# A change to a kernel

A Trainium2 kernel in raw Bass. Each change is traced through the code before it is run; then its result is given, and at the end why.

## The inputs

From the reference program:

~~~python
D_MODEL = 1024
BATCH = 1
SEQ = 1024
DEPTH = 1
DEC_BATCH = 8
DEC_SEQ = 1
PAST_LEN = 512
PAGE_SIZE = 128
D_MIX = D_MODEL
D_GROUP = D_MIX // 4
HEAD_DIM = D_GROUP // 4
H_FOX = D_GROUP // HEAD_DIM
H_NSA = D_GROUP // HEAD_DIM
G_NSA = 2
H_MEM = D_GROUP // HEAD_DIM
D_FOX = H_FOX * HEAD_DIM
D_NSA = H_NSA * HEAD_DIM
D_POOL = D_GROUP
D_MEMX = H_MEM * HEAD_DIM
KV_NSA = G_NSA * HEAD_DIM
POOL_WINDOWS = (2, 4, 8, 16)
N_POOL_GROUPS = len(POOL_WINDOWS)
POOL_GW = D_POOL // N_POOL_GROUPS
POOL_BUF = max(POOL_WINDOWS) - 1
N_MEM = 256
NSA_BLOCK = 64
NSA_TOPN = 16
NSA_WINDOW = 512
NSA_CMP_HID = 256
Q_BLOCK = 128
FGT_BIAS_MEAN = 3.0
RMS_EPS = 1e-6
NEG_INF = -1e30
FORCE_SCORE = 1e4
D_IN = 3 * D_FOX + H_FOX + D_NSA + 6 * KV_NSA + 3 * H_NSA + D_POOL + D_MEMX + D_MIX
kernel_name = "hymba_fox_nsa_pool_decoder_step"
F32 = jnp.float32
_drawn_inputs = setup_inputs
def setup_inputs(seed: int = 0) -> dict:
    key = jax.random.key(seed)
    k = jax.random.split(key, 24)
    n_pages = PAST_LEN // PAGE_SIZE
    n_used = DEC_BATCH * n_pages
    n_phys = n_used + max(1, n_used // 4)
    w_buf = min(NSA_WINDOW, PAST_LEN)
    def nrm(kk, shape, s=1.0):
        return s * jax.random.normal(kk, shape, F32)
    return {
        "x_prompt": nrm(k[0], (BATCH, SEQ, D_MODEL)),
        "x_sample": nrm(k[1], (DEC_BATCH, DEC_SEQ, D_MODEL)),
        "cache_fox_kv": nrm(k[2], (DEPTH, n_phys, PAGE_SIZE, 2, H_FOX, HEAD_DIM)),
        "cache_fox_lf": jax.nn.log_sigmoid(FGT_BIAS_MEAN + nrm(k[3], (DEPTH, n_phys, PAGE_SIZE, H_FOX))),
        "cache_nsa_kv": nrm(k[4], (DEPTH, n_phys, PAGE_SIZE, 4, G_NSA, HEAD_DIM)),
        "state_nsa_win": nrm(k[5], (DEPTH, DEC_BATCH, w_buf, 2, G_NSA, HEAD_DIM)),
        "state_pool": nrm(k[6], (DEPTH, DEC_BATCH, POOL_BUF, D_POOL)),
        "cache_mem_kv": nrm(k[7], (DEPTH, DEC_BATCH, N_MEM, 2, H_MEM, HEAD_DIM)),
        "page_table": jax.random.permutation(k[8], n_phys)[:n_used].reshape(DEC_BATCH, n_pages).astype(jnp.int32),
        "mem_prompt": nrm(k[9], (BATCH, N_MEM, D_MODEL)),
        "norm_g": 1.0 + nrm(k[10], (DEPTH, D_MODEL), 0.05),
        "w_in": nrm(k[11], (DEPTH, D_MODEL, D_IN), D_MODEL ** -0.5),
        "b_fgt": FGT_BIAS_MEAN + nrm(k[12], (DEPTH, H_FOX), 0.5),
        "nsa_pe": nrm(k[13], (DEPTH, 2, NSA_BLOCK, HEAD_DIM), 0.1),
        "nsa_w1": nrm(k[14], (DEPTH, 2, NSA_BLOCK * HEAD_DIM, NSA_CMP_HID), (NSA_BLOCK * HEAD_DIM) ** -0.5),
        "nsa_w2": nrm(k[15], (DEPTH, 2, NSA_CMP_HID, HEAD_DIM), (NSA_CMP_HID / 2.0) ** -0.5),
        "pool_w": nrm(k[16], (DEPTH, N_POOL_GROUPS, POOL_GW, POOL_GW), POOL_GW ** -0.5),
        "pool_scale": 1.0 + nrm(k[17], (DEPTH, D_POOL), 0.1),
        "w_mem_kv": nrm(k[18], (DEPTH, D_MODEL, 2 * D_MEMX), D_MODEL ** -0.5),
        "w_out": nrm(k[19], (DEPTH, D_MIX, D_MODEL), D_MIX ** -0.5),
        "final_g": 1.0 + nrm(k[20], (D_MODEL,), 0.05),
    }
def setup_inputs(seed=0):
    import zlib
    import numpy as np
    out = dict(_drawn_inputs(seed))
    spreads = {}
    factors = {'cache_fox_lf': 4.847, 'nsa_pe': 4.883}
    for name, (base, spread) in spreads.items():
        noise = np.random.default_rng([zlib.crc32(name.encode()), seed]).standard_normal(out[name].shape)
        drawn = base * np.exp(spread * noise) if base else spread * noise
        out[name] = jnp.asarray(drawn.astype(out[name].dtype))
    for name, factor in factors.items():
        out[name] = (out[name] * factor).astype(out[name].dtype)
    return out
~~~

## The kernel

This version passes the check below. Parts that the changes do not touch are left out, as marked.

~~~python
from contextlib import ExitStack
import concourse.bass as bass
from concourse import mybir
F32 = mybir.dt.float32
F32R = mybir.dt.float32r
BF16 = mybir.dt.bfloat16
I32 = mybir.dt.int32
ALU = mybir.AluOpType
ACT = mybir.ActivationFunctionType
AX = mybir.AxisListType
P = 128
D = 1024
# ... lines 13 to 58 left out
MEM_U, FOX_U, NSA_U = attention_units()
UNITS = MEM_U + FOX_U + NSA_U
WIN_U = next(u for u in range(len(UNITS)) if UNITS[u][0] == "win" and UNITS[u][2] >= WIN_T)
NSA_0 = len(MEM_U) + len(FOX_U)
FOX_0 = len(MEM_U)
G0 = [0]
for _u in UNITS:
    G0.append(G0[-1] + 2 * ((_u[4] + 3) // 4))
def groups(u):
    nk = UNITS[u][4]
    cuts = (0, nk) if nk <= 4 else (0, (nk + 1) // 2, nk)
    parts = [(e, c, d - c) for e in range(2) for c, d in zip(cuts, cuts[1:])]
    return [(G0[u] + n, *part) for n, part in enumerate(parts)]
STEPS = [("item", 0), ("item", 1), ("item", 2), ("item", 3), ("part", 0), ("item", 4), ("item", 5), ("part", 1),
         ("item", 6), ("part", 2), ("item", 7), ("part", 3), ("item", 8), ("part", 4), ("item", 9), ("take", 0),
         ("part", 5), ("item", 10), ("take", 1), ("project", 2), ("pe", 0), ("pair", 0), ("pair", 1), ("take", 2),
         ("project", 3), ("pair", 2), ("pair", 3), ("take", 3), ("project", 4), ("natural", 3), ("take", 4),
         ("project", 5), ("natural", 4), ("take", 5), ("project", 6), ("pair", 4), ("pair", 5), ("take", 6),
         ("project", 7), ("natural", 6), ("take", 7), ("first", 0), ("natural", 7), ("project", 8), ("take", 8),
         ("attend", 0),
         ("chunk", 27), ("gates", 0), ("pair", 6), ("chunk", 28), ("chunk", 29), ("take", 9),
         ("chunk", 30), ("natural", 9), ("forget", 0), ("forget", 1), ("chunk", 31), ("chunk", 32), ("take", 10),
         ("chunk", 33), ("natural", 10), ("chunk", 34), ("chunk", 35), ("take", 11),
         ("chunk", 36), ("first", 1), ("pair", 7), ("chunk", 37), ("chunk", 38), ("take", 12), ("attend", 1),
         ("project", 13), ("natural", 2), ("natural", 5), ("take", 13), ("gather", 0),
         ("project", 14), ("natural", 13), ("take", 14),
         ("project", 15), ("take", 15), ("compress", 0), ("pair", 8), ("pair", 9), ("gather", 1),
         ("project", 16), ("pair", 10), ("pair", 11), ("natural", 15), ("take", 16),
         ("project", 17), ("pair", 12), ("pair", 13), ("pair", 14), ("pair", 15), ("take", 17),
         ("project", 18), ("natural", 17), ("compressed", 0), ("take", 18),
         ("compress", 1), ("cmp_scores", 0), ("natural", 18), ("compressed", 1),
         ("project", 19), ("cmp_turn", 0), ("take", 19),
         ("chunk", 60), ("natural", 19), ("cmp_out", 0), ("chunk", 61), ("first", 2), ("cmp_out", 1), ("chunk", 62),
         ("take", 20), ("attend", 2),
         ("project", 21), ("natural", 20), ("take", 21), ("pool_mean", 0),
         ("project", 22), ("take", 22), ("pool_mean", 1),
         ("project", 23), ("pool_last", 0), ("pool_map", 0), ("take", 23),
         ("project", 24), ("take", 24), ("sample_new", 0),
         ("project", 25), ("take", 25), ("pool_map", 1), ("sample_keys", 0), ("sample_values", 0), ("mix", 0)]
SPARE = {("forget", 0): (None, 3), ("forget", 1): (None, 4), ("natural", 18): (0, 1), ("compressed", 1): (None, 2), ("natural", 19): (3, 4)}
O_AT = {"fox": 0, "mem": 2, "sel": 4, "win": 4, "pool": 6}
CHUNK = [0, 1, 6, 7, 2, 3, 4, 5]
Q_AT = {"mem": 2, "fox": 0, "sel": 0, "win": 0}
K_AT = {"mem": 6, "fox": 4, "sel": 4, "win": 6}
PHASE = [(0, len(MEM_U)), (len(MEM_U), len(MEM_U) + len(FOX_U)), (len(MEM_U) + len(FOX_U), len(UNITS))]
ZK = AT["z", 3]
KEY_SLOT = {(i, c): 2 * i + c for i in range(4) for c in range(2)}
def score_bank(u, e):
    if u in (PHASE[0][0], PHASE[1][0], PHASE[2][0]):
        return 4 + e
    if u == PHASE[2][0] + 1:
        return 3 + e
    return 2 * e + (u % 2 if UNITS[u][4] <= 4 else 0)
def prob_slot(u):
    return u % 2 * 2048
def even(g):
    return (g + 1) // 2
def odd(g):
    return g // 2
def build(nc, x_p, x_s, c_fox, c_lf, c_nsa, st_win, st_pool, c_mem, ptab, mem_p, norm_g, w_in, b_f, pe_, w1,
          w2, pool_w, pool_s, w_mem, w_out, fin_g,
          y_p, y_s, o_foxkv, o_lf, o_nsakv, o_nsawin, o_pool, o_memkv, o_foxkv_s, o_lf_s, o_nsakv_s, o_win_s,
          o_pool_s):
    with ExitStack() as ctx:
        def sb(name, shape, dt=F32):
            return ctx.enter_context(nc.sbuf_tensor(name, shape, dt))
        def sem(name):
            return ctx.enter_context(nc.semaphore(name))
        ctx.enter_context(nc.allow_non_contiguous_dma(reason="small strided rows"))
        forget_rows = nc.dram_tensor("forget_rows", [H, T], F32, kind="Internal")
        HH = sb("HH", [P, KC * TT], F32R)
        HL = sb("HL", [P, KC * TT], F32R)
        WR = sb("WR", [P, 2, KC, P])
        WH = sb("WH", [P, 2, KC, P], F32R)
        WL = sb("WL", [P, 2, KC, P], F32R)
        AUG = sb("AUG", [P, 8, TT])
        XT = sb("XT", [P, TT])
        NAT = sb("NAT", [P, NQ * 512])
        VW = sb("VW", [P, NQ * P])
# ... lines 138 to 146 stand in the diff
        m_cmp = sb("m_cmp", [P, NQ, NCB], BF16)
        FORGET = [AUG[:, 6, 0:T], AUG[:, 7, 0:T], VW[:, :], XT[:, 0:T]]
        RAMP = OB[:, 8192:8192 + T]
        RAMPW = NAT[:, :].rearrange("p (t c) -> p t c", t=NQ)[:, 0:WIN_T + 1, 0:P]
        seen0 = sb("seen0", [P, NCB])
        lf = sb("lf", [P, NQ + 1, H])
        fga = sb("fga", [P, NQ + 1, 16])
        bfb = sb("bfb", [P, H])
        stat = sb("stat", [P, 64])
        rms = sb("rms", [P, 32])
        epsc = sb("epsc", [P, 1])
        QKN = sb("QKN", [P, 12, NB])
        QNs, KNs = QKN[0:DH], QKN[DH:P, 0:8]
        VS = sb("VS", [P, 8, NB])
        KCa = sb("KCa", [P, 2, NCB])
        CB = sb("CB", [P, H, NCB])
        KCs = sb("KCs", [P, NB * SCB])
        VCP = sb("VCP", [96, 2 * P])
        VCs = VCP[0:NB * SCB, 0:P]
        pes = VCP[64:96, :].rearrange("p (k c) -> p k c", k=2)
        W2 = sb("W2", [P, 2, 2, DH])
        PLW = sb("PLW", [P, 2, DH])
        PLT = sb("PLT", [P, 2, NB])
        rcnt = sb("rcnt", [P, 2, 16])
        peb = sb("peb", [P, 2])
        cs = sb("cs", [P, 96])
        onesc = sb("onesc", [P, 1])
        SLC = sb("SLC", [P, 1])
        BC = sb("BC", [P, SCB])
        GC = sb("GC", [P, 2])
        E8 = sb("E8", [P, NB])
        XC = cs
        ptb = sb("ptb", [1, NB * NPG], I32)
        oTs = VS
        Z_COLS = [(j, slice(0, T)) for j in range(7)] + [(7, slice(0, CH)), (7, slice(CH, 2 * CH)), (7, slice(2 * CH, T))]
        TH = WH[:, :, :, :].rearrange("p s k c -> p (s k c)")
        TL = WL[:, :, :, :].rearrange("p s k c -> p (s k c)")
        gg = NAT[:, 3072:3072 + KC * NB].rearrange("p (k b) -> p k b", k=KC)
        def gated(t):
            return gg if t == NQ else oT[:, :, t * P:(t + 1) * P]
        def part_of(x_, t):
            return x_[:, (1 - t % 2) * 1024:(2 - t % 2) * 1024].rearrange("p (k c) -> p k c", k=KC)[:, :, 0:P if t < NQ else NB]
        def products(t):
            return 8 if t < 2 else 9 if t < 5 else 10
        def sums_at(u):
            if UNITS[u][0] == "mem":
                return KW[:, u % 2 * 256:(u % 2 + 1) * 256], VW[:, 0:256]
            if UNITS[u][0] == "fox":
                return KW[:, u % 2 * P:(u % 2 + 1) * P], KW[:, 256:256 + P]
            return XT[:, u % 2 * P:(u % 2 + 1) * P], XT[:, 512:512 + P]
        def item_dst(rows_x, rows_mem, i, half):
            k = slice(4 * half, 4 * half + 4)
            if i < 9:
                return rows_x[:, k, i * P:i * P + (NB if i == 8 else P)]
            return rows_mem[:, k, (i - 9) * P:(i - 8) * P]
        def gated_part(u):
            return XT[:, 640 + u % 3 * P:640 + (u % 3 + 1) * P]
        def turned_p(u, e, b, n):
            c = (0 if UNITS[u][0] == "mem" else 2 * TT) + e * 1024 + b * P
            return AUG[:, 0:4, :].rearrange("p s t -> p (s t)")[:, c:c + n * P]
        GS = sb("GS", [48, 16])
        MH = sb("MH", [P, H])
        MASK = sb("MASK", [P, NB, H])
        SELM = sb("SELM", [P, 96])
        OACC = sb("OACC", [P, DH])
        peT = sb("peT", [P, 2 * NJ])
        PLS = VW[:, 768:896].rearrange("p (j c) -> p j c", j=2)
        slope_row = VW[:, 896:1024]
        FG = VW[:, 512:512 + (NQ + 1) * 16].rearrange("p (t c) -> p t c", t=NQ + 1)
        hh = HH[:, 0:KC * TT].rearrange("p (k t) -> p k t", k=KC)
        hl = HL[:, 0:KC * TT].rearrange("p (k t) -> p k t", k=KC)
        woh, wol = hh[:, :, 0:D], hl[:, :, 0:D]
        nat = NAT[:, :].rearrange("p (t c) -> p t c", t=NQ)
        vw = VW[:, :].rearrange("p (t c) -> p t c", t=NQ)
        kw = KW[:, :].rearrange("p (t c) -> p t c", t=4)
        oT = OB[:, 0:8192].rearrange("p (c t) -> p c t", c=KC)
        FT = OB[:, 4096:4096 + NJ * (R_ALL + 1)].rearrange("p (j r) -> p j r", j=NJ)
        xr = OB[:, 0:4096].rearrange("p (s c) -> p s c", s=4)
        xn = OB[:, 4096:6144].rearrange("p (s c) -> p s c", s=2)
        gbc = OB[:, 6144:7168]
        def pair_slot(q):
            if q < 12:
                where = NAT[:, 1024 + q * 256:1024 + (q + 1) * 256]
            elif q < 16:
                where = PP[:, (q - 8) * 256:(q - 7) * 256]
# ... lines 232 to 236 left out
        w1s = PP[:, :].rearrange("p (s j e) -> p s j e", s=4, j=4)
        HS = KW[:, 0:2 * R_ALL].rearrange("p (a r) -> p a r", a=2)
        PS = ctx.enter_context(nc.psum_tensor("PS", [P, 8, 512], F32))
        def bk(i):
            return PS[:, i, :]
# ... lines 242 to 306 left out
        s_pb = sem("s_pb")
# ... lines 308 to 362 left out
        ring = PP[:, :].rearrange("p (s c) -> p s c", s=4)
# ... lines 364 to 384 left out
        STP = [PP[0:NB, 3152:3216], PP[0:NB, 3216:3408], PP[0:NB, 3408:3856], NAT[0:NB, 3096:4056]]
        POOLD = NAT[:, 0:2048].rearrange("p (j t) -> p j t", j=2)
        VTMP = OB[:, OT0:OT0 + 512]
        v_rings = [[NAT[:, 1024:2048], PP[:, 2048:2560], PP[:, 2560:3072], PP[:, 3072:3584]],
                   [AUG[:, 0, 0:1024], AUG[:, 1, 0:512], AUG[:, 1, 512:1024], AUG[:, 2, 0:512]]]
        XW = WR[:, :, :, :].rearrange("p s k c -> p s (k c)")
        def wo_raw(j):
            if j < 2:
                return WR[:, (NT + j) % 2, :, :]
            if j < 4:
                return PP[:, (j % 2) * 1024:(j % 2 + 1) * 1024].rearrange("p (k c) -> p k c", k=KC)
# ... lines 396 to 399 left out
        def _(pe):
            mm, tr = nc.tensor.matmul, nc.tensor.transpose
# ... lines 402 to 418 left out
            def item(i):
# ... lines 420 to 426 left out
                for half in range(2):
                    if i:
                        pe.wait_ge(s_lo, 2 * i - 1 + half)
                    for k in range(4):
                        last = tr(bk(6 + half)[:, k * P:k * P + rows],
                                  src[:, (4 * half + k) * P:(4 * half + k + 1) * P], ident[0:rows, 0:rows])
# ... lines 433 to 470 left out
                t = slice(c * CH, (c + 1) * CH)
                for k in range(KC):
                    last = passes(bk(3 * s + c)[:, 0:CH], (WH[:, s, k, :], WL[:, s, k, :]), (hh[:, k, t], hl[:, k, t]), k)
                if c == 2:
                    last.then_inc(s_proj, 1)
            def project_part(m, c):
                if c == 0:
                    pe.wait_ge(s_split, m + 1)
                pe.wait_ge(s_lo, (6, 12, 18)[c])
                t = slice(c * CH, (c + 1) * CH)
                for k in range(KC):
                    last = passes(bk(3 * m + c)[:, 0:CH], (WH[:, m, k, :], WL[:, m, k, :]), (hh[:, k, t], hl[:, k, t]), k)
                if c == 2:
                    last.then_inc(s_proj, 1)
            def project_chunk(m, c):
                s = m % 2
                if c == 0:
                    pe.wait_ge(s_split, m + 1)
                    taken(m - 1)
                t = slice(c * CH, (c + 1) * CH)
                for k in range(KC):
                    last = passes(bk(1 + c)[:, 0:CH], (WH[:, s, k, :], WL[:, s, k, :]), (hh[:, k, t], hl[:, k, t]), k)
                last.then_inc(s_proj if c == 2 else s_zp, 1)
            def taken(m):
                pe.wait_ge(s_eva, m + 1)
                pe.wait_ge(s_evd, DVE_TAKES[m + 1])
            def natural(m):
                what = TILES[m][0]
                taken(m)
                spare = SPARE.get(("natural", m))
                halves = {"memk": ((0,), (1,)), "memv": ((0,), (1,)), "kw": ((4, 5), (6, 7))}.get(
                    what, (range(4), range(4, 8)))
                for side, tiles in enumerate(halves):
                    out = spare_job(side, spare[side]) if spare else job_a() if side == 0 else job_d()
                    for n, t in enumerate(tiles):
                        if what == "memk":
                            last = tr(out[:, n * P:(n + 1) * P], AUG[:, 6 + TILES[m][1], t * P:(t + 1) * P], ident[:, :])
                        elif what == "foxk":
                            last = tr(out[:, n * P:(n + 1) * P], AUG[:, 4 + TILES[m][1], t * P:(t + 1) * P], ident[:, :])
                        elif what in ("ks", "kw"):
                            slot = {"ks": 4, "kw": 6}[what]
                            for a in range(2):
                                last = tr(out[:, n * P + a * DH:n * P + a * DH + DH],
                                          AUG[0:DH, slot + a, t * P:(t + 1) * P], ident[0:DH, 0:DH])
                        else:
                            last = tr(out[:, n * P:(n + 1) * P], XT[:, t * P:(t + 1) * P], ident[:, :])
                    last.then_inc(s_TA if side == 0 else s_TD, 1)
            def scores(u):
                what, j, i, k0, nk = UNITS[u]
                done = u - 2 if nk <= 4 and u and UNITS[u - 1][4] <= 4 else u - 1
                if done >= 0 and UNITS[done][0] == "mem":
                    pe.wait_ge(s_P, 2 * (done + 1))
                elif done >= 0:
                    pe.wait_ge(s_nm, 2 * (done + 1))
                q, k = AUG[:, Q_AT[what] + j, :], AUG[:, K_AT[what] + j, :]
                if what == "mem":
                    for a in range(2):
                        for e in range(2):
                            r = slice(e * DH, (e + 1) * DH)
                            last = mm(bk(score_bank(u, e))[:, a * NMEM:(a + 1) * NMEM],
                                      q[r, (2 * i + a) * P:(2 * i + a + 1) * P], k[r, 0:NMEM], start=True, stop=True)
                    last.then_inc(s_S, 1)
                    return
                masks = {nk - 1: m_diag} if what == "fox" and i == 3 else {}
                parts = [(c, min(4, nk - c), e) for c in range(0, nk, 4) for e in range(2)]
                inside = {c: [b for b in masks if c <= b < c + 4] for c in range(0, nk, 4)}
                for c, n, e in parts:
                    r = slice(e * DH, (e + 1) * DH)
                    last = mm(bk(score_bank(u, e) + c // 4)[:, 0:n * P], q[r, i * P:(i + 1) * P],
                              k[r, (k0 + c) * P:(k0 + c + n) * P], start=True, stop=not inside[c])
                for c, n, e in parts:
                    for b in inside[c]:
                        last = mm(bk(score_bank(u, e) + c // 4)[:, (b - c) * P:(b - c + 1) * P], identb[:, :],
                                  masks[b][:, :], start=False, stop=(b == inside[c][-1]))
                last.then_inc(s_S, 1)
            def turn_p(u):
                pe.wait_ge(s_P, 2 * (u + 1))
                for g, e, c, n in groups(u):
                    if g >= 3:
# ... lines 550 to 556 stand in the diff
                pe.wait_ge(s_cA, even(G0[u + 1]))
                pe.wait_ge(s_cD, odd(G0[u + 1]))
                if u:
                    pe.wait_ge(s_on, u)
                wide = 2 if what == "mem" else 1
                for b in range(2 if what == "mem" else nk):
                    for e in range(2):
                        h, t = 2 * j + e, k0 + b
                        v = {"fox": nat[:, t, 256 + h * DH:256 + (h + 1) * DH],
                             "mem": nat[:, t, 256 + h * DH:256 + (h + 1) * DH],
                             "sel": nat[:, t, 384 + j * DH:384 + (j + 1) * DH],
                             "win": vw[:, t, j * DH:(j + 1) * DH]}[what]
                        if what == "mem":
                            p_ = turned_p(u, e, 0, 4).rearrange("p (a t c) -> p t a c", a=2, t=2)[:, b]
                        else:
                            p_ = turned_p(u, e, b, 1)
                        mm(bk(7)[e * DH:(e + 1) * DH, 0:wide * P], v, p_, start=(b == 0),
                           stop=(b == (1 if what == "mem" else nk - 1)))
                pe.wait_ge(s_rb, u + 1)
                for a in range(wide):
                    last = tr(bk(7)[:, (2 + a) * P:(3 + a) * P], sums_at(u)[0][:, a * P:(a + 1) * P], ident[:, :])
                last.then_inc(s_pv, 1)
            def attend(u0, u1):
                jobs_taken()
                turn_p(u0)
                if u0 == 0:
                    taken(8)
                elif u0 == FOX_0:
                    taken(12)
                scores(u0 + 1)
                if u0 == NSA_0:
                    taken(20)
                for u in range(u0 + 2, u1 + 2):
                    if u < u1:
                        scores(u)
                    weigh_v(u - 2)
                    if u - 1 < u1:
                        turn_p(u - 1)
                pe.wait_ge(s_on, u1)
                pe.wait_ge(s_cA, even(G0[u1]))
                pe.wait_ge(s_cD, odd(G0[u1]))
            def pair_job(n, kind):
                out = job_a() if n % 2 == 0 else job_d()
                pe.wait_ge(s_pair[n], 64 * (kind + 1))
                for a in range(2):
                    q = 16 * kind + 2 * n + a
                    for g in range(2):
                        for r in range(2):
                            last = mm(out[r * DH:(r + 1) * DH, (2 * g + a) * P:(2 * g + a + 1) * P],
                                      pair_slot(q)[:, r, g * DH:(g + 1) * DH], ident[:, :], start=True, stop=True)
                last.then_inc(s_TA if n % 2 == 0 else s_TD, 1)
                mark["pair", kind, n] = (s_TA, nA[0]) if n % 2 == 0 else (s_TD, nD[0])
            def pe_turn():
                pe.wait_ge(s_cst, 96)
                out = job_d()
                for kind in range(2):
                    last = tr(out[:, kind * NJ:(kind + 1) * NJ], pes[:, kind, :], ident[64:96, 64:96])
                last.then_inc(s_TD, 1)
            def compress(kind):
                a, d = mark["pair", 7 if kind == 0 else 15]
                pe.wait_ge(s_fA, a)
                pe.wait_ge(s_fD, d)
                pe.wait_ge(s_fta, kind + 1)
                pe.wait_ge(s_ftd, kind + 1)
                for c in range(8):
                    n = 8 * kind + c
                    pe.wait_ge(s_w1[n % 4], 16 * (n // 4 + 1))
                    for jj in range(4):
                        j = 4 * c + jj
                        for e in range(2):
                            last = mm(bk(3 * kind + e)[:, 0:R_ALL + 1], w1s[:, n % 4, jj, e * P:(e + 1) * P], FT[:, j, :],
                                      start=(j == 0), stop=(j == NJ - 1))
                    last.then_inc(s_w1u, 1)
            def compress_out(kind):
                pe.wait_ge(s_hs, kind + 1)
                if kind == 0:
                    out = job_a()
                    for a in range(2):
                        mm(out[0:DH, 0:R_PROMPT], W2[:, 0, a, :], HS[:, a, 0:R_PROMPT], start=(a == 0), stop=(a == 1))
# ... lines 636 to 662 left out
            def forget_t(half):
# ... lines 664 to 666 left out
                for t in range(4):
                    last = tr(out[0:H, t * P:(t + 1) * P], lf[:, 4 * half + t, :], ident[:, :])
# ... lines 669 to 680 left out
            def cmp_turn():
                pe.wait_ge(s_cm, 1)
                for half in range(2):
                    out = job_a() if half == 0 else job_d()
                    for t in range(4 * half, 4 * half + 4):
                        last = tr(out[:, (t % 4) * P:(t % 4 + 1) * P], PP[:, 2048 + t * P:2048 + (t + 1) * P], ident[:, :])
                    last.then_inc(s_TA if half == 0 else s_TD, 1)
            def cmp_out(j):
# ... lines 689 to 691 left out
                for half in range(2):
                    out = job_a() if half == 0 else job_d()
                    p0 = (1536, 3328)[half]
                    mm(out, PP[:, 3072 + j * P:3072 + (j + 1) * P], PP[:, p0:p0 + 512],
                       start=True, stop=True).then_inc(s_TA if half == 0 else s_TD, 1)
            def pool_last():
                taken(22)
                out = job_a()
                for j in range(2):
                    last = tr(out[0:15, j * P:(j + 1) * P], PP[:, j * 1056 + T:j * 1056 + T + 15], ident[:, :])
# ... lines 702 to 711 left out
            def sample_new():
                for q in range(2):
                    out = job_a() if q == 0 else job_d()
                    for n in range(4):
                        last = tr(out[0:NB, n * P:(n + 1) * P], VS[:, 4 * q + n, :], ident[:, :])
                    last.then_inc(s_TA if q == 0 else s_TD, 1)
                out = job_a()
                for n in range(8):
                    last = tr(out[0:NB, n * DH:(n + 1) * DH], KNs[:, n, :], ident[DH:P, DH:P])
# ... lines 721 to 724 left out
            def keys_t(b):
                for jn, (side, br, blocks) in enumerate(JOBS):
# ... lines 727 to 738 left out
                    for n, (pg, a) in enumerate(blocks):
                        last = tr(out[:, n * P:(n + 1) * P], ring[:, br, pg * width + a * P:pg * width + a * P + P],
                                  ident[:, :])
# ... lines 742 to 780 left out
            def sample_values():
                pe.wait_ge(s_psd, 1)
                out = job_a()
                for j in range(2):
                    last = tr(out[:, j * NB:(j + 1) * NB], PSUMS[:, j * P:(j + 1) * P], ident[0:NB, 0:NB])
# ... lines 786 to 797 left out
                for pg in range(NPG):
                    last = tr(out[:, pg * P:(pg + 1) * P], X[:, pg * P:(pg + 1) * P], ident[:, :])
# ... lines 800 to 802 left out
                tr(out[0:NB, 0:P], XN8[:, :], ident[:, :])
                tr(out[0:NB * SCB, P:P + 32], XC[0:32, 16:16 + NB * SCB], ident[0:32, 0:32]).then_inc(s_TD, 1)
# ... lines 805 to 937 left out
        def _(act):
            act1 = nc.scalar.activation
            nA, own = [0], [0]
            def link(ins):
                own[0] += 1
                ins.then_inc(s_a, 1)
                act.wait_ge(s_a, own[0])
# ... lines 945 to 970 left out
            def take(m):
# ... lines 972 to 999 left out
                else:
                    copy(VS[0:DH, VSI[what, j], :], news)
                    if what == "pool":
                        copy(cut(PP[0:DH, j * 1056 + 15:j * 1056 + 15 + TT]), src).then_inc(s_eva, 1)
# ... lines 1004 to 1031 left out
            def exps(u):
                for e in range(2):
# ... lines 1034 to 1037 left out
                    if UNITS[u][0] == "mem":
                        for a in range(2):
                            k = 4 * (u % 4) + 2 * e + a
                            last = act1(PP[:, c + a * NMEM:c + (a + 1) * NMEM],
                                        bk(score_bank(u, e))[:, a * NMEM:(a + 1) * NMEM], ACT.Exp,
                                        bias=stat[:, k:k + 1], accum_out=stat[:, 16 + k:17 + k])
                    else:
                        k = 4 * (u % 4) + e
                        last = act1(PP[:, c:c + nk * P], PP[:, c:c + nk * P], ACT.Exp, bias=stat[:, k:k + 1],
# ... lines 1047 to 1076 left out
            for step, n in STEPS:
# ... lines 1078 to 1124 left out
                elif step == "cmp_scores":
                    act.wait_ge(s_cmv, 1)
                    act1(PP[:, 512:1024], PP[:, 512:1024], ACT.Exp).then_inc(s_cma, 1)
                elif step == "cmp_turn":
                    out = job()
                    done(copy(PP[:, 1536:2048], out))
# ... lines 1131 to 1180 left out
                elif step == "mix":
                    for t in range(NQ + 1):
# ... lines 1183 to 1187 left out
                        act1(XW[0:rows, s, :], PP[0:rows, s * 1024:(s + 1) * 1024], ACT.Square,
# ... lines 1189 to 1194 left out
        def _(dve):
            v = nc.vector
            nD, own = [0], [0]
            def link(ins):
                own[0] += 1
                ins.then_inc(s_v, 1)
                dve.wait_ge(s_v, own[0])
# ... lines 1202 to 1226 left out
            def take(m):
# ... lines 1228 to 1252 left out
                else:
                    v.tensor_copy(VS[DH:P, VSI[what, j], :], news)
                    if what == "pool":
                        if j == 0:
                            v.memset(PP[:, 0:15], 0.0)
                            v.memset(PP[:, 1056:1071], 0.0)
                        last = v.tensor_copy(cut(PP[DH:P, j * 1056 + 15:j * 1056 + 15 + TT]), src)
# ... lines 1260 to 1270 left out
            def negmax(u):
# ... lines 1272 to 1275 left out
                for e in range(2):
# ... lines 1277 to 1289 left out
                    out, src = PP[:, c:c + nk * P], flat(score_bank(u, e), nk)
# ... lines 1291 to 1349 left out
            def pool_mean(j):
# ... lines 1351 to 1353 left out
                U = PP[:, j * 1056:j * 1056 + 15 + T]
                A, B = NAT[:, 2048:2048 + 15 + T], PP[:, 2112:2112 + 15 + T]
# ... lines 1356 to 1408 left out
            for step, n in STEPS:
                if step == "item":
# ... lines 1411 to 1415 left out
                    if n == 10:
                        v.tensor_tensor(GS[:, :], ident[0:48, 0:16], ident[0:48, 32:48], ALU.add).then_inc(s_gs, 1)
# ... lines 1418 to 1439 left out
                elif step == "gates":
# ... lines 1441 to 1458 left out
                    link(v.tensor_tensor(slope_row, slope_row, ident[:, :], ALU.mult))
# ... lines 1460 to 1482 left out
                elif step == "compressed":
                    if n == 1:
                        out = job(SPARE["compressed", 1][1])
                        link(v.memset(PP[:, 3072:3328], 0.0))
                        for h in range(H):
                            r = slice(32 * h, 32 * h + NCB)
                            v.tensor_copy(PP[r, 3072 + h * DH:3072 + (h + 1) * DH], out[r, h * DH:(h + 1) * DH])
# ... lines 1490 to 1493 left out
                elif step == "cmp_scores":
                    out = job()
                    E = PP[:, 512:1024].rearrange("p (i h n) -> p i h n", i=NQ, h=H)
                    E3 = PP[:, 512:1024].rearrange("p (q n) -> p q n", n=NCB)
# ... lines 1498 to 1503 left out
                    Eh = PP[:, 512:1024].rearrange("p (i c) -> p i c", i=NQ)
# ... lines 1505 to 1518 left out
                    link(v.memset(PP[:, 2048:3072], 0.0))
                    v.tensor_tensor(PP[:, 2048:3072].rearrange("p (q n) -> p q n", n=32)[:, :, 0:NCB], E3,
                                    cs[:, 64:96].unsqueeze(2).to_broadcast([P, 32, NCB]), ALU.mult).then_inc(s_cm, 1)
                elif step == "cmp_turn":
                    out = job()
                    done(v.tensor_copy(PP[:, 3328:3840], out))
# ... lines 1525 to 1592 left out
                elif step == "sample_values":
                    link(v.tensor_reduce(MH[:, :], ident[:, :].rearrange("p (q h) -> p h q", h=H), AX.X, ALU.add))
# ... lines 1595 to 1601 left out
                    perm = ident[:, :].rearrange("p (r b a o) -> p r o a b", r=4, b=NB, a=2)
# ... lines 1603 to 1638 left out
                    gate_product(9)
                    out_lo(5)
                    out_lo(6)
                    out_lo(7)
                    gate_lo(1)
                    dve.wait_ge(s_fA, mark["X"])
                    dve.wait_ge(s_fD, nD[0])
                    for i in (6, 7):
                        for r in (slice(32, 64), slice(64, 96)):
                            last = v.memset(bk(i)[r, :].rearrange("p (b c) -> p b c", b=2)[:, :, P:256], 0.0)
                    last.then_inc(s_vz, 1)
                elif step == "mix":
                    def sample_pair(p):
                        dve.wait_ge(s_vr, 8 * (p + 1))
                        tmp = VTMP.rearrange("p (q d) -> p q d", d=DH)
                        v.tensor_tensor(tmp, bk(6 + p % 2).rearrange("p (q d) -> p q d", d=DH),
                                        MASK[:, 2 * p:2 * p + 2, :].rearrange("p b h -> p (b h)").unsqueeze(2)
                                        .to_broadcast([P, 8, DH]), ALU.mult).then_inc(s_ve, 1)
                        dve.wait_ge(s_ve, p + 1)
                        part = OACC if p == 0 else XC[:, 0:DH]
                        link(v.tensor_reduce(part[:, 0:DH], VTMP.rearrange("p (q d) -> p d q", d=DH), AX.X, ALU.add))
                        if p:
                            link(v.tensor_tensor(OACC[:, :], OACC[:, :], part[:, 0:DH], ALU.add))
                    def sample_own():
                        dve.wait_ge(s_vn, 1)
                        tmp = VTMP[:, 0:256].rearrange("p (q d) -> p q d", d=DH)
                        rows = slice(0, 96)
                        link(v.tensor_tensor(tmp[rows], bk(6)[rows, 0:256].rearrange("p (q d) -> p q d", d=DH),
                                             MH[rows, :].unsqueeze(2).to_broadcast([96, H, DH]), ALU.mult))
                        link(v.tensor_reduce(XC[rows, 0:DH], VTMP[rows, 0:256].rearrange("p (q d) -> p d q", d=DH),
                                             AX.X, ALU.add))
                        v.tensor_tensor(OACC[rows, :], OACC[rows, :], XC[rows, 0:DH], ALU.add).then_inc(s_vt, 1)
                    def final(t):
                        rows = NB if t == NQ else P
                        dve.wait_ge(s_ys, t + 1)
                        if t == 0:
                            dve.wait_ge(s_gf, 16)
                        y1 = PP[0:rows, (t % 2) * 1024:(t % 2 + 1) * 1024]
                        link(v.reciprocal(rms[0:rows, 16 + t:17 + t], rms[0:rows, 16 + t:17 + t]))
                        v.scalar_tensor_tensor(out=y1, in0=y1, scalar=rms[0:rows, 16 + t:17 + t], in1=gf[0:rows, :],
                                               op0=ALU.mult, op1=ALU.mult).then_inc(s_yo, 1)
                    for t in range(NQ + 1):
                        if t in (1, 3, 5):
                            sample_pair(t // 2)
                        if t == 7:
                            sample_pair(3)
                            sample_own()
                            sample_outputs()
                            v.tensor_tensor(gg, oTs[:, :, :], AUG[:, :, T:TT], ALU.mult).then_inc(s_g, 1)
                        if t > 0 and t + 1 <= NQ:
                            gate_lo(t + 1)
                        if t > 0:
                            final(t - 1)
                        rows = NB if t == NQ else P
                        s = t % 2
                        dve.wait_ge(s_y, t + 1)
                        dve.wait_ge(s_xf[s], 16 * (t // 2 + 1))
                        if t >= 2:
                            dve.wait_ge(s_yst[s], 16 * (t // 2))
                        y1 = PP[0:rows, s * 1024:(s + 1) * 1024]
                        if t < NQ:
                            v.tensor_tensor(y1, PS[:, 2 * s:2 * s + 2, :].rearrange("p a c -> p (a c)"),
                                            XW[:, s, :], ALU.add).then_inc(s_y1, 1)
                        else:
                            y2 = PS[:, 0:2, :].rearrange("p a c -> p (a c)")
                            link(v.tensor_tensor(y1, y2[0:NB], XW[0:NB, s, :], ALU.add))
                            last = v.tensor_tensor(y1, y2[32:32 + NB], y1, ALU.add)
                            last.then_inc(s_y1, 1)
                    final(NQ)
                assert (step, n) not in mark or mark[step, n][1] == nD[0], (step, n, mark[step, n], nD)
        @block.gpsimd
        def _(pool):
            g = nc.gpsimd
            own = [0]
            def link(ins):
                own[0] += 1
                ins.then_inc(s_pb, 1)
                pool.wait_ge(s_pb, own[0])
# ... lines 1717 to 1722 stand in the diff
            def split(s, landed, hi_, lo_, count):
                pool.wait_ge(s_w[s], landed)
                g.tensor_tensor(hi_, WR[:, s, :, :], ones, ALU.mult).then_inc(s_wcp, 1)
                pool.wait_ge(s_wcp, count)
                g.tensor_tensor(lo_, WR[:, s, :, :], hi_.bitcast(F32), ALU.subtract).then_inc(s_split, 1)
                pool.wait_ge(s_split, count)
            def split_pair(it):
                for s in range(2):
                    used, landed, count = it * 2 + (s - 1), it * 16 + 16, it * 2 + (s + 1)
                    pool.wait_ge(s_proj, used)
                    split(s, landed, WH[:, s, :, :], WL[:, s, :, :], count)
            pool.wait_ge(s_pc, 1)
            for s in range(2):
                split(s, 16, WH[:, s, :, :], WL[:, s, :, :], s + 1)
            with pool.Fori(1, 3) as it:
                split_pair(it)
            with pool.Fori(3, 4) as it:
                split_pair(it)
            pool.wait_ge(s_wg, 16)
            pool.wait_ge(s_proj, 7)
            split(0, 80, WH[:, 0, :, :], WL[:, 0, :, :], 9)
            g.tensor_tensor(WH[:, 0, :, 32:48], WL[:, 0, :, 0:16].bitcast(F32), ones[:, :, 0:16], ALU.mult).then_inc(s_gw, 1)
            pool.wait_ge(s_proj, 8)
            split(1, 80, WH[:, 1, :, :], WL[:, 1, :, :], 10)
            for h in range(H):
                g.memset(slope_row[:, h:P:H], SLOPES[h])
            g.iota(BC[:, :], pattern=[[BLK, SCB]], base=BLK - 1 - PAST, channel_multiplier=0,
                   allow_small_or_imprecise_dtypes=True)
            g.iota(rcnt[:, :, :], pattern=[[0, 2], [1, 16]], base=1, channel_multiplier=0,
                   allow_small_or_imprecise_dtypes=True)
            g.memset(GC[:, :], 1.0)
            link(g.tensor_copy(identb[:, :], ident[:, :]))
            link(g.memset(m_diag[:, :], 0.0))
            link(g.affine_select(out=m_diag[:, :], in_=m_diag[:, :], compare_op=ALU.is_ge, fill=NEG, base=0,
                                 pattern=[[-1, P]], channel_multiplier=1))
            link(g.memset(m_win[:, :], 0.0))
            link(g.affine_select(out=m_win[:, :], in_=m_win[:, :], compare_op=ALU.is_ge, fill=NEG, base=0,
                                 pattern=[[1, P]], channel_multiplier=-1))
            link(g.memset(m_cmp[:, :, :], 0.0))
            link(g.affine_select(out=m_cmp[:, :, :], in_=m_cmp[:, :, :], compare_op=ALU.is_ge, fill=NEG,
                                 base=-(BLK - 1), pattern=[[P, NQ], [-BLK, NCB]], channel_multiplier=1))
            link(g.memset(seen0[:, :], 1.0))
            link(g.affine_select(out=seen0[:, :], in_=seen0[:, :], compare_op=ALU.is_ge, fill=0.0,
                                 base=-(BLK - 1), pattern=[[-BLK, NCB]], channel_multiplier=1))
            for br in range(4):
                r = slice(32 * br, 32 * br + 32)
                link(g.memset(E8[r, :], 1.0))
                link(g.affine_select(out=E8[r, :], in_=E8[r, :], compare_op=ALU.is_ge, fill=0.0, base=0,
                                     pattern=[[-H, NB]], channel_multiplier=1))
                link(g.affine_select(out=E8[r, :], in_=E8[r, :], compare_op=ALU.is_ge, fill=0.0, base=H - 1,
                                     pattern=[[H, NB]], channel_multiplier=-1))
            link(g.iota(CB[:, :, :], pattern=[[0, H], [BLK, NCB]], base=BLK - 1, channel_multiplier=0,
                        allow_small_or_imprecise_dtypes=True))
            for h in range(H):
                last = g.tensor_scalar(CB[:, h, :], CB[:, h, :], SLOPES[h], None, ALU.mult)
            last.then_inc(s_pc, 1)
            pool.wait_ge(s_pc, 2)
            with pool.Fori(5, 7) as it:
                split_pair(it)
            pool.wait_ge(s_aug, 64)
            for u in range(FOX_0 + 2, NSA_0):
                _, j, i, _, _ = UNITS[u]
                if u == FOX_0 + 4:
                    pool.wait_ge(s_proj, 13)
                    split(0, 16 * 8, WH[:, 0, :, :], WL[:, 0, :, :], 15)
                if u >= FOX_0 + 4:
                    pool.wait_ge(s_nm, 2 * (u - 1))
                for e in range(2):
                    last_block = FORGET[2 * j + e][:, i * P:(i + 1) * P]
                    g.tensor_tensor(last_block, last_block, m_diag[:, :], ALU.add).then_inc(s_fm, 1)
            pool.wait_ge(s_proj, 14)
            split(1, 16 * 8, WH[:, 1, :, :], WL[:, 1, :, :], 16)
            with pool.Fori(8, 11) as it:
                split_pair(it)
            pool.wait_ge(s_proj, 21)
            split(0, 16 * 12, WH[:, 0, :, :], WL[:, 0, :, :], 23)
            for u in range(NSA_0, len(UNITS)):
                what, j, i, _, _ = UNITS[u]
                dst = oT[:, O_AT[what] + j, i * P:(i + 1) * P]
                pool.wait_ge(s_on, u + 1)
                if u > NSA_0:
                    pool.wait_ge(s_oa, u - NSA_0)
                g.tensor_tensor(dst, dst, gated_part(u), ALU.add).then_inc(s_oa, 1)
            pool.wait_ge(s_proj, 22)
            split(1, 16 * 12, WH[:, 1, :, :], WL[:, 1, :, :], 24)
            with pool.Fori(12, NT // 2) as it:
                split_pair(it)
            pool.wait_ge(s_proj, NT - 2)
            split(0, 16 * (NT // 2 + 1), WH[:, 0, :, :], WL[:, 0, :, :], NT)
        @block.sync
        def _(sp):
            xp, xs = x_p[0], x_s[:, 0, :]
            win, wout = w_in[0], w_out[0]
            def load_x(i):
                src = mem_p[0, (i - 9) * P:(i - 8) * P, :] if i >= 9 else xs if i == 8 else xp[i * P:(i + 1) * P, :]
                rows = NB if i == 8 else P
                if i >= 4:
                    sp.wait_ge(s_xn, i - 3)
                sp.dma_start(xr[0:rows, i % 4, :], src).then_inc(s_x[i % 4], 16)
            def load_w(m):
                if m >= 2:
                    sp.wait_ge(s_split, m - 1)
                if m == AT["gate", 0]:
                    for dst, c, sem_ in ((slice(0, H), C_F, s_w[m % 2]), (slice(H, 16), C_G, s_wg)):
                        sp.dma_start(WR[:, m % 2, :, dst],
                                     win[:, c:c + dst.stop - dst.start].rearrange("(k p) c -> p k c", p=P)).then_inc(sem_, 16)
                    return
                what, _, c = TILES[m]
                src = (w_mem[0] if what in ("memk", "memv") else win)[:, c:c + P]
                sp.dma_start(WR[:, m % 2, :, :], src.rearrange("(k p) c -> p k c", p=P)).then_inc(s_w[m % 2], 16)
            def page(i):
                return sp.value_load(ptb[0:1, bass.ds(i, 1)], min_val=0, max_val=c_fox.shape[1] - 1)
            def load_pair(q):
                kind, n, half = q // 16, (q % 16) // 2, q % 2
# ... lines 1837 to 2057 left out
            for t in range(NQ + 1):
# ... lines 2059 to 2062 left out
                sp.dma_start(y_s[:, 0, :] if t == NQ else y_p[0, t * P:(t + 1) * P, :],
                             PP[0:rows, (t % 2) * 1024:(t % 2 + 1) * 1024]).then_inc(s_yst[t % 2], 16)
# ... lines 2065 to 2091 left out
~~~

## The check

Each version is built for the chip and then run in the instruction-level simulator with its race detector on. The run must end, and the outputs must be finite and agree with the reference within bounds. A version can fail by a data race, a semaphore race, a deadlock, NaN or inf, wrong values, a read of memory that it has not written, or a refusal by the build. The simulator fills memory that was never written with NaN and refuses most reads of bytes that still belong to an earlier tile.

## Change 1, to the kernel above

~~~diff
--- before.py
+++ after.py
@@ -138,9 +138,12 @@
         KW = sb("KW", [P, 4 * P])
         with nc.sbuf_tensor("MR", [P, 2, KC, NMEM], F32R) as mem_rows:
             mth, mtl = mem_rows[:, 0, :, :], mem_rows[:, 1, :, :]
+        with nc.sbuf_tensor("PR", [P, 4 * 1024], F32R) as turned_rows:
+            PPR = turned_rows[:, :]
         PP = sb("PP", [P, 4 * 1024])
         OB = sb("OB", [P, 4096 + NJ * (R_ALL + 1)])
         ident = sb("ident", [P, P])
+        identr = sb("identr", [P, P], F32R)
         identb = sb("identb", [P, P], BF16)
         m_diag = sb("m_diag", [P, P], BF16)
         m_win = sb("m_win", [P, P], BF16)
@@ -550,7 +553,7 @@
                         pe.wait_ge(s_cA if g % 2 else s_cD, even(g - 2) if g % 2 else odd(g - 2))
                     for b in range(c, c + n):
                         p0 = prob_slot(u) + e * 1024 + b * P
-                        last = tr(bk(4 + g % 3)[:, (b - c) * P:(b - c + 1) * P], PP[:, p0:p0 + P], ident[:, :])
+                        last = tr(bk(4 + g % 3)[:, (b - c) * P:(b - c + 1) * P].bitcast(F32R), PPR[:, p0:p0 + P], identr[:, :])
                     last.then_inc(s_pT, 1)
             def weigh_v(u):
                 what, j, i, k0, nk = UNITS[u]
@@ -1717,6 +1720,7 @@
             link(g.memset(ident[:, :], 0.0))
             link(g.affine_select(out=ident[:, :], in_=ident[:, :], compare_op=ALU.not_equal, fill=1.0, base=0,
                                  pattern=[[-1, P]], channel_multiplier=1))
+            link(g.tensor_copy(identr[:, :], ident[:, :]))
             g.memset(epsc[:, :], EPS)
             g.memset(onesc[:, :], 1.0).then_inc(s_pc, 1)
             ones = onesc[:, 0:1].unsqueeze(2).to_broadcast([P, KC, P])
~~~

### Trace

1. The hunks, in order.
 - The allocation hunk adds "PR" [P, 4096] F32R, opened and closed before `PP = sb("PP", [P, 4 * 1024])`, with the view `PPR` kept. It also adds `identr` [P, P] F32R.
 - `turn_p` now transposes `PPR[:, p0:p0 + P]` by `identr` into `bk(4 + g % 3)` bitcast to F32R.
 - Pool gets `link(g.tensor_copy(identr[:, :], ident[:, :]))` before the `s_pc` increment.

2. Does PR cover the same bytes as PP? MR is 2*8*256*4 = 16384 bytes, PR is 4096*4 = 16384, and PP is 16384. MR and PR are each released by leaving their `with`, and PP is then placed from the same free point after KW. The language releases the tensor on leaving the context, so PR and PP start together if the next allocation takes the space just freed. The working kernel already keeps views into released MR. Element p0 of PPR is therefore byte 4*p0 of PP.

3. Are the indices in range? `prob_slot(u)` is 0 or 2048. For e=1 and b=7, p0 = 2048 + 1024 + 896 = 3968, and the slice ends at 4096, the last column. At u=0, e=0, b=0, p0 = 0. A middle trip, u=3, e=0, b=2, gives 2048 + 256 = 2304. All stay inside PPR.

4. Who writes PPR before the first read? No printed line writes under that name. The bytes come from `act1(PP[:, c:c + nk * P], ..., ACT.Exp, ...)`, or from the mem form of it, in F32. `turn_p(u)` begins with `pe.wait_ge(s_P, 2 * (u + 1))`, that is 2 at u=0, 8 at u=3 and 2*len(UNITS) on the last. The increments of `s_P` are in omitted lines, but that wait is unchanged. By address the bytes are written and ordered, so NaN from unwritten memory does not follow.

5. Can a builder check object because an F32 producer feeds an F32R read? The other printed F32R matmul operands, `WH` and `WL`, are written as F32R by Pool. Here the producer names PP in F32 and the consumer names PR. A check by tensor would find no producer of PR; a check by address would find an F32 one. The Trainium skill does not say that an F32R operand needs a rounded producer. This stays open as the main risk of refusal.

6. Are the transpose operands legal? Input and identity are both F32R in SBUF, and the output is viewed as F32R in PSUM. The Trainium skill's PSUM page states that transposes write the input dtype uncast, so the F32R view matches. Each output is 128 columns of 4 bytes, 512 bytes, and at most four fit in one 2 KiB bank. The page's half-word warning covers 1- and 2-byte elements only. The bitcast leaves addresses unchanged, and later copies read the same 4-byte words.

7. Does the identity survive? 0.0 and 1.0 are exact at any reduced mantissa. If F32R trims the probabilities, both their size and their use count: the Exp takes a negated-maximum bias, giving values up to about 1, and the row sums come from `accum_out` in F32. Trimming would leave a small relative error per weight. The compressed-attention weights take another path: `cmp_turn` still transposes `PP[:, 2048 + t * P...]` with `ident`. No large value follows.

8. Is `identr` ready? On Pool the affine_select is linked, so its `s_pb` wait completes before the copy. The copy is linked as well, so it finishes before `g.memset(onesc...).then_inc(s_pc, 1)`. `own` counts the extra increment, 3 instead of 2, and every later link shifts by itself. PE's first `turn_p` waits for `s_P`, which follows scores of tiles projected from weights that Pool split after `pool.wait_ge(s_pc, 1)`. That chain closes the order.

9. Are the bank waits intact? `pe.wait_ge(s_cA if g % 2 else s_cD, even(g - 2) if g % 2 else odd(g - 2))` guards bank reuse at distance three: g=3 reuses bank 4, used by g=0. `s_pT` still rises once per group, on the last transpose. No count moves.

10. Is there space? PR takes no lasting room; identr takes 512 bytes. Printed tensors with TT=1032 and R_ALL=160: through OB 203680; ident to lf 205424; fga to CB 207428; KCs to PLT 210308; rcnt to ptb 211036; GS to peT 212140. With identr the total is 212652, against about 208 KiB, leaving little. Tensors in omitted lines could change this; the printed total fits.

11. Forecast: no race, count or index fault is found. The riskiest access is the F32R read of bytes written as F32 under PP. Step 2's placement and the `s_P` wait settle its bytes and their order. What also remains is a builder refusal over the dtype or the thin space, neither shown. A pass is the likelier result.

Verdict before the run: it passes the check (chance of passing: 62 in 100).

### Result

The version passed the check.

## Why change 1 passed

A near version failed with a data race:

~~~text
RaceCondition: Single-core race (core 0)
WRITE(identr) without proper synchronization with prior op READ(identr) which is PE instruction #587, but this WRITE is only synchronized with PE instructions through #526.
Prior Instruction I-735 :  PE Matmult out=[dt.float32r@PS_set+2560:[[4096, 128], [1, 128]]] in=[dt.float32r@identr_set:[[128, 128], [1, 128]], dt.float32r@PR_set+1024:[[4096, 128], [1, 128]]] start_tensor_calc=True stop_tensor_calc=True is_transpose=True tile_size=(128, 128) tile_position=(0, 0) 
Current Instruction I-8315 :  PL TensorCopy wait:S[s_pb]>=3 out=[dt.float32r@identr_set:[[128, 128], [1, 128]]] in=[dt.float32@ident_set:[[128, 128], [1, 128]]]  update:S[s_pb]++1
~~~

From that version to this one:

~~~diff
--- before.py
+++ after.py
@@ -1721,4 +1721,5 @@
             link(g.affine_select(out=ident[:, :], in_=ident[:, :], compare_op=ALU.not_equal, fill=1.0, base=0,
                                  pattern=[[-1, P]], channel_multiplier=1))
+            link(g.tensor_copy(identr[:, :], ident[:, :]))
             g.memset(epsc[:, :], EPS)
             g.memset(onesc[:, :], 1.0).then_inc(s_pc, 1)
@@ -1756,5 +1757,4 @@
             g.memset(GC[:, :], 1.0)
             link(g.tensor_copy(identb[:, :], ident[:, :]))
-            link(g.tensor_copy(identr[:, :], ident[:, :]))
             link(g.memset(m_diag[:, :], 0.0))
             link(g.affine_select(out=m_diag[:, :], in_=m_diag[:, :], compare_op=ALU.is_ge, fill=NEG, base=0,
~~~

The place most easily broken is the first read of `identr`, in `turn_p(0)` inside `("attend", 0)`. In this version the copy is linked: `pool.wait_ge(s_pb, own[0])` completes it before Pool reaches any `split`. PE's projections wait on those splits (`pe.wait_ge(s_split, m + 1)`), and `turn_p` waits on `s_P` behind the scores made from them. So every PE read follows the write.

The near version put the copy after `link(g.tensor_copy(identb[:, :], ident[:, :]))`, behind `pool.wait_ge(s_proj, 8)` and the split that brings `s_split` to 10. The chunk step for tile 9, `("chunk", 27)`, comes after `("attend", 0)` and needs only 10. The next split, to 11, is the first that follows the copy. Nothing printed makes the first attention wait for it.

The message fits: the read takes `PR_set+1024` into `PS_set+2560`, which is group 1 of unit 0 (e=1, bank 5). The write is ordered only after PE #526, likely through `s_proj` 8, while the read is #587.

The rule comes from the message: a write must be ordered with another engine's read of the same bytes. The overlay of PR on PP held in the run.

On a chip. No chip run of this version is shown, and a pass in the simulator leaves that open.

The trace in hindsight. Step 8 decided it: the linked copy stands before the splits whose results PE awaits. Its count, 3 links instead of 2, recounts correctly. Step 5's list of printed F32R operands leaves out `HH` and `HL`, which the projections read as `hh` and `hl`. The sum in step 10, 212652, also recounts, using R_ALL=160, which is derived rather than printed. The pass settles the doubts of steps 2, 5 and 10 for this builder and simulator: the placement works, the F32R read of bytes written as F32 under PP is accepted, and the space suffices. Steps 4 and 7 lean on left-out lines for the `s_P` increments and the negated maximum in `stat`; step 5 left the builder's rule open.

To carry over. When a new constant is filled by one engine and read by another, find the semaphore that the reader waits on and check that the fill completes before the writer's increment of it; a fill later in the writer's stream is not covered by earlier increments.
